# A change to a kernel

A Trainium2 kernel in raw Bass. Each change is traced through the code before it is run; then its result is given, and at the end why.

## The inputs

From the reference program:

~~~python
D_MODEL = 1024
BATCH = 1
SEQ = 512
DEPTH = 1
CHUNK = 64
MEM_LEN = 256
Q_BLOCK = 128
EPS = 1e-6
RET_HEADS = 4
RET_DK = D_MODEL // RET_HEADS
RET_DV = 2 * RET_DK
RET_THETA_BASE = 10000.0
DIFF_HEADS = 8
DIFF_DK = D_MODEL // (2 * DIFF_HEADS)
DIFF_DV = 2 * DIFF_DK
ROPE_THETA = 500000.0
ROT_DIM = DIFF_DK // 4
LAMBDA_INIT_SCALE = 0.1
MEM_HEADS = 4
MEM_DH = D_MODEL // MEM_HEADS
D_FF = 2816
N_BRANCHES = 3
RET_QK_W = RET_HEADS * RET_DK
RET_V_W = RET_HEADS * RET_DV
DIFF_QK_W = DIFF_HEADS * 2 * DIFF_DK
DIFF_V_W = DIFF_HEADS * DIFF_DV
MEM_Q_W = MEM_HEADS * MEM_DH
GATE_W = N_BRANCHES * D_MODEL
IN_SPLITS = (RET_QK_W, RET_QK_W, RET_V_W, RET_V_W, DIFF_QK_W, DIFF_QK_W, DIFF_V_W, MEM_Q_W, GATE_W)
D_IN = int(sum(IN_SPLITS))
IN_OFFSETS = tuple(int(o) for o in np.cumsum(IN_SPLITS)[:-1])
DEPTH_2 = 2
A_HEADS = 4
A_DK = 128
A_DV = 128
CONV_K = 4
B_HEADS = 4
B_DK = 128
B_DV = 128
C_HEADS = 16
C_KV_HEADS = 4
C_GROUP = C_HEADS // C_KV_HEADS
C_HD = 64
def setup_inputs(seed=0):
    out = dict(first_inputs(seed))
    for name, value in second_inputs(seed + 1).items():
        if name != "x":
            out[name + "_2"] = value
    return out
def setup_inputs(seed=0):
    import zlib
    import numpy as np
    out = dict(_drawn_inputs(seed))
    spreads = {}
    factors = {'b_gate': 8.0,
     'mem_norm': 8.0,
     'mem_q_norm': 8.0,
     'mem_k_norm': 8.0,
     'i_bias_b_2': 200.0,
     'diff_q_norm': 7.387,
     'diff_k_norm': 8.0,
     'diff_lambda_q1': 6.206,
     'diff_lambda_k1': 8.0,
     'diff_lambda_q2': 6.114,
     'diff_lambda_k2': 8.0,
     'diff_subln': 6.778,
     'ffn2_norm': 7.231,
     'sinks_c_2': 2.765}
    for name, (base, spread) in spreads.items():
        noise = np.random.default_rng([zlib.crc32(name.encode()), seed]).standard_normal(out[name].shape)
        drawn = base * np.exp(spread * noise) if base else spread * noise
        out[name] = __import__('jax').numpy.asarray(drawn.astype(out[name].dtype))
    for name, factor in factors.items():
        out[name] = (out[name] * factor).astype(out[name].dtype)
    return out
~~~

## The kernel

This version passes the check below. Parts that the changes do not touch are left out, as marked.

~~~python
from contextlib import ExitStack
import math
import numpy as np
import concourse.bass as bass
from concourse import mybir
F32 = mybir.dt.float32
F32R = mybir.dt.float32r
I32 = mybir.dt.int32
ALU = mybir.AluOpType
ACT = mybir.ActivationFunctionType
AX = mybir.AxisListType.X
T = 512
D = 1024
EPS = 1e-6
PT = 4
RR = 4
RS = 6
NTMP = 7
AHEAD = 1
NSLOT = 20
NSM = 640
LAM_INIT = 0.8 - 0.6 * math.exp(-0.3 * 0)
C_ID, C_ONE, C_TRI, C_SWD, C_SWC, C_MD, C_BAND, C_B2, C_INV, C_LV = 0, 128, 256, 384, 512, 640, 768, 1024, 1026, 1032
NCST = C_LV + 7 * 128
def constants():
# ... lines 26 to 48 left out
    c[:, C_INV + 2] = np.tile(cinv, 4)
# ... lines 50 to 63 left out
def _cols(a, n):
    return np.ascontiguousarray(np.asarray(a).reshape(n, 128).T)
def _rep(a, n):
    return np.broadcast_to(np.asarray(a).reshape(1, n), (128, n))
QORDER = [(8 * p + j, 8 * p + 4 + j) for p in range(2) for j in range(4)]
LAMS = ("diff_lambda_q1", "diff_lambda_k1", "diff_lambda_q2", "diff_lambda_k2")
def _bq(i):
    b = np.asarray(i["b_qkv_c_2"]).reshape(-1)
    out = np.zeros((128, 10), np.float32)
    for t, (a, c) in enumerate(QORDER):
        out[0:64, t] = b[64 * a:64 * a + 64]
        out[64:128, t] = b[64 * c:64 * c + 64]
    out[:, 8] = b[1024:1152]
    out[:, 9] = b[1152:1280]
    return out
VEC = [
# ... lines 80 to 84 left out
    ("dq", 1, lambda i: np.tile(np.asarray(i["diff_q_norm"]).reshape(64, 1), (2, 1))),
    ("dk", 1, lambda i: np.tile(np.asarray(i["diff_k_norm"]).reshape(64, 1), (2, 1))),
# ... lines 87 to 105 left out
VOFF = {}
NVEC = 0
# ... lines 108 to 110 left out
KNOWN = {}
class Marks:
    def __init__(self, ctx, nc, known):
        self.ctx, self.nc, self.known = ctx, nc, known
        self.sems, self.count, self.value, self.step = {}, {}, {}, 0
    def sem(self, part):
        if part not in self.sems:
            self.sems[part] = self.ctx.enter_context(self.nc.semaphore(part))
        return self.sems[part]
    def up(self, engine, name, *i, by=1):
        part = engine + "_" + name.partition("_")[0]
        self.count[part] = self.count.get(part, 0) + by
        assert (name, *i) not in self.value, (name, *i)
        self.value[name, *i] = part, self.count[part], self.step
        return self.sem(part), by
    def at(self, name, *i):
        if not self.known:
            return self.sem("any"), 1
        part, count, _ = self.known[name, *i]
        return self.sem(part), count
    def step_of(self, name, *i):
        return self.known[name, *i][2] if self.known else 0
WHOLE = ("n1", "nmix", "nff", "nfin", "na", "nr", "nf0", "nc1", "nf1")
GROUPS = [[0, 1]] + [list(range(g, g + 4)) for g in range(2, 22, 4)]
WG, WU, WD = ("ffn1_w_gate", "ffn2_w_gate"), ("ffn1_w_up", "ffn2_w_up"), ("ffn1_w_down", "ffn2_w_down")
O_RQ, O_RK, O_RV, O_RG, O_DQ, O_DK, O_DV, O_MQ, O_G = 0, 1024, 2048, 4096, 6144, 7168, 8192, 9216, 10240
BOFF = 2056
MQS = (0, 1, 4, 2, 3, 5, 6, 7)
SLOT = [dict(q=0, k=1, v=2, T=3, qd=4, L=5, at=6, U=7, X=8), dict(q=9, k=10, v=11, T=12, qd=13, L=14, at=15, U=16, X=17),
# ... lines 140 to 179 left out
        before = f[:2] if f[0][0] == "r_out" else f[:1]
# ... lines 181 to 237 left out
    def ml(h, first=True):
        return ([("m_q", h), ("m_k", h), ("m_og", h)] if first else []) + [
            ("m_w", h), ("m_sc", h, 0), ("m_sc", h, 1), ("m_sc", h, 2), ("m_sc", h, 3), ("m_nd", h), ("m_f", h), ("m_fin", h)]
# ... lines 241 to 253 left out
def plan_mixout(n, w):
    return [("to", n, m) for m in range(8)]
# ... lines 256 to 288 left out
def plan():
    p = plan_ffn(0) + plan_ret() + plan_diff() + plan_mem() + plan_ffn(1) + plan_ab()
    p += [("o_open", "w_out_ab_2", k) for k in (0, 1, 2, 4, 5, 6, 7, 3)] + [("ple", 0, 0)] + [("to", "nab", m) for m in range(8)]
    p += plan_feed(0, "nab", "nf0", "ns0")
    p += plan_swa() + [("ple", 1, 0)] + [("to", "nco", m) for m in range(8)]
    return p + plan_feed(1, "nco", "nf1", "ns1")
# ... lines 295 to 301 left out
        elif kind in ("nqm", "nkm"):
# ... lines 303 to 309 left out
        elif kind in ("r_fac", "d_t1", "m_f"):
# ... lines 311 to 334 left out
PLAN = split(plan())
LATE = {"vector": {}, "scalar": {}, "gpsimd": {}}
def turns(engine):
    place = {s: n + LATE[engine][s] + math.copysign(0.5, LATE[engine][s]) if s in LATE[engine] else n for n, s in enumerate(PLAN)}
    return sorted((p, min(n, math.floor(p)), s) for n, (s, p) in enumerate(place.items()))
MUL, ADD, SUB, MAX, MIN, POW = ALU.mult, ALU.add, ALU.subtract, ALU.max, ALU.min, ALU.pow
TWO_PI_HI, TWO_PI_MID = 6.28125, float(np.float32(0.0019350051879882812))
TURN = (TWO_PI_HI, TWO_PI_MID, float(2 * math.pi - TWO_PI_HI - TWO_PI_MID))
PI_LO = float(np.float32(3.1415925))
MAGIC = 12582912.0
def program(nc, x_in, mem_in, p_in, pos1, pos2, lam_in, vec_in, cst_in, dm_in, wst, out, total, dry=False):
    blocks = []
    with ExitStack() as ctx:
        sb = lambda n, s, d=F32: ctx.enter_context(nc.sbuf_tensor(n, s, d))
        PS = ctx.enter_context(nc.psum_tensor("PS", [128, 8, 512], F32))
        X = sb("X", [128, 8, T])
        HH, HL = sb("HH", [128, 8, T], F32R), sb("HL", [128, 8, T], F32R)
        AH, AL = sb("AH", [128, 8, T], F32R), sb("AL", [128, 8, T], F32R)
        ACC = sb("ACC", [128, 8, T])
        AR = sb("AR", [128, NSLOT, T])
        RAW = sb("RAW", [128, RR, PT * 128])
        WH, WL = sb("WH", [128, RS, PT * 128], F32R), sb("WL", [128, RS, PT * 128], F32R)
        CST = sb("CST", [128, NCST])
        TAB = sb("TAB", [128, 4, T])
        VC = sb("VC", [128, NVEC])
        TMP = sb("TMP", [128, NTMP, T])
        SM = sb("SM", [128, NSM])
        LAM = sb("LAM", [128, 8])
        RBT = sb("RBT", [128, T + 256])
        RB, RBM = RBT[:, 0:T], RBT[:, T:T + 256]
        SC = sb("SC", [128, 16, 16])
        SR = sb("SR", [128, 4, 16])
        Z = sb("Z", [128, 6, 32])
        marks = Marks(ctx, nc, {} if dry else KNOWN)
        at = marks.at
# ... lines 370 to 378 left out
        x, acc, ar, tmp, tab = [(lambda i, a=a: a[:, i, :]) for a in (X, ACC, AR, TMP, TAB)]
        DM = AR[:, 16:20, :].rearrange("p a t -> p (a t)")
# ... lines 381 to 391 left out
        def small(stage, key, n):
            if (stage, key) not in place:
                place[stage, key] = place.get(stage, 0)
                place[stage] = place[stage, key] + n
                assert place[stage] <= NSM, (stage, key)
            a = place[stage, key]
            return SM[:, a:a + n]
        NORM = {"n1": ("a", 1 / D, 8, 4, 1, 1.0), "nmix": ("b", 1 / D, 8, 4, 1, 1.0), "nmem": ("c", 1 / D, 8, 2, 1, 1.0),
# ... lines 400 to 411 left out
        NORM["nkm"] = ("c", 1 / 256, 4, 2, 4, 1.0)
        def last(n):
            return NORM[n][2] - (1 if (n if isinstance(n, str) else n[0]) in WHOLE else 2)
        def nw(n):
            st, _, _, nt, ncol, _ = NORM[n]
            key = n if isinstance(n, str) else (n[0], n[1] % 2)
            return small(st, key, 3 * nt * ncol).rearrange("p (a c) -> p a c", a=3)
        def nwt(n, a):
            return nw(n)[:, a, :].rearrange("p (t c) -> p t c", t=NORM[n][3])
        def nr(n):
            return nwt(n, 2)
        mem_gain = small("c", "mem_gain", 2)
        mem_scale = small("c", "mem_scale", 16).rearrange("p (t c) -> p t c", t=4)
        def eighth(h):
            return small("b", ("d_eighth", h % 2), 8).rearrange("p (t c) -> p t c", t=4)
        def d_stats(h):
            return small("b", ("d_st", h % 2), 32).rearrange("p (t c) -> p t c", t=4)
        def d_once(h):
            return small("b", ("d_once", h % 2), 4).rearrange("p (t c) -> p t c", c=1)
        def q_scale(h):
            return small("e", ("q_scale", h), 4).rearrange("p (t c) -> p t c", c=1)
        def sq(n, k):
            s, a, b = {"na": (0, 1, 2), "nmem": (6, 0, 1), "nf0": (0, 1, 2), "nf1": (0, 1, 2), "nc1": (0, 1, 2)}.get(n, (6, 4, 5))
            return tmp(s if k == 0 else (a, b)[(k - 1) % 2])
        bank_of, last_out, given, turn, lent = {}, [None] * 8, [0] * 8, [0], {}
        started = []
        def lend(label):
            i = min(range(8), key=lambda b: (marks.step_of(*last_out[b]) if last_out[b] else -1, given[b]))
            turn[0] += 1
            given[i] = turn[0]
            before, last_out[i], bank_of[label] = last_out[i], label, i
            return [before] if before else []
        def psum(*label):
            return PS[:, bank_of[label], :]
        def tensor(e):
            def up(name, *i):
                return marks.up("pe", name, *i)
            def bank(*label):
                for mark in lend(label):
                    e.wait_ge(*at(*mark))
                return PS[:, bank_of[label], :]
            def block(name, l, rows, cols):
                i = len(blocks)
                p, c = i // PT, (i % PT) * 128
                blocks.append((name, l, rows, cols))
                if i % PT == 0:
                    e.wait_ge(*at("panel_hi", p))
                return i, WH[:, p % RS, c:c + 128], WL[:, p % RS, c:c + 128]
            def mm(o, l, r, a, z):
                return e.matmul(o, l, r, start=a, stop=z, skip_group_check=True)
            def mm3(o, w, xh, xl, a, z, need_lo=None):
                i, h, lo = w
                first = mm(o, h, xh, a, False)
                if i % PT == 0 and i:
                    first.then_inc(*up("panel_used", i // PT - 1))
                if need_lo:
                    e.wait_ge(*at(*need_lo))
                mm(o, h, xl, False, False)
                if i % PT == 0:
                    e.wait_ge(*at("panel_lo", i // PT))
                return mm(o, lo, xh, False, z)
            def lin(done, label, name, l, cols, ks, opd="H", need=None, n=T, rows=0, rowlist=None):
                o = bank(*label)[:, 0:n]
                hh, ll = (HH, HL) if opd == "H" else (AH, AL)
                for j, k in enumerate(ks):
                    w = block(name, l, rowlist[j] if rowlist else [(rows + 128 * j, 1, 128)], cols)
                    hi, lo = need(k) if need else (None, None)
                    if hi:
                        e.wait_ge(*at(*hi))
                    z = mm3(o, w, hh[:, k, 0:n], ll[:, k, 0:n], j == 0, j == len(ks) - 1, lo)
                z.then_inc(*up("mm", *done))
            def row_of(outs, k, first, last, tiles, opd, need=None, done=None, rowlist=None):
                hh, ll = (HH, HL) if opd == "H" else (AH, AL)
                for j, (o, (name, l, cols)) in enumerate(zip(outs, tiles)):
                    w = block(name, l, rowlist[k] if rowlist else [(128 * k, 1, 128)], cols)
                    hi, lo = need if need and j == 0 else (None, None)
                    if hi:
                        e.wait_ge(*at(*hi))
                    z = mm3(o, w, hh[:, k, :], ll[:, k, :], first, last, lo)
                if done:
                    z.then_inc(*up("mm", *done))
            def tok_row(outs, k, name, l, col, ncol, opd, first, last, done=None):
                hh, ll = (HH, HL) if opd == "H" else (AH, AL)
                ws = [block(name, l, [(128 * k, 1, 128)], [(col + 128 * j, 1, 128)]) for j in range(ncol // 128)]
# ... lines 496 to 510 left out
            def columns(o, col, q, ind, first, nt=4):
                for t in range(nt):
                    z = mm(o[:, 64 * t + col:64 * t + col + ind.shape[1]], quarter(q, t), ind, first and t == 0, True)
                return z
            def turned(label, done, src, n=4):
                o = bank(*label)
                for t in range(n):
                    z = e.transpose(quarter(o, t), src(t), ident)
                z.then_inc(*up("mm", *done))
            def spread(n, label, done, col=0):
                e.wait_ge(*at("factor", n))
                r = nr(n)
                turned(label, done, lambda t: r[:, t, col:col + 1].to_broadcast([128, 128]), NORM[n][3])
# ... lines 524 to 526 left out
            for marks.step, (kind, *i) in enumerate(PLAN):
                started.append(-(-len(blocks) // PT))
                if kind == "fac":
                    n = i[0]
                    K = NORM[n][2]
                    o = bank("factor", n)
                    e.wait_ge(*at("gathered_fin" if n == "nfin" else "gathered", n, last(n)))
                    z = columns(o, 0, sq(n, 0), one1, True, NORM[n][3])
                    if last(n) < K - 1:
                        e.wait_ge(*at("square", n, K - 1))
                        z = columns(o, 0, sq(n, K - 1), one1, False, NORM[n][3])
                    z.then_inc(*up("mm", "fac", n))
                elif kind == "bc":
# ... lines 540 to 934 left out
                elif kind == "to":
                    n, m = i
                    if m > 2 and n == "nab":
                        lin(("to", n, m), ("mix_out", n, m), "w_out_ab_2", 0, cc(128 * m), range(8), "A")
                    elif m > 2:
                        lin(("to", n, m), ("mix_out", n, m), "w_o_c_2", 0, cc(128 * m), range(8), "A", rowlist=SWA_ROWS)
                elif kind == "grow" and i[0] in ("nab", "nco"):
                    n, k = ({"nab": "nf0", "nco": "nf1"}[i[0]], i[1])
                    lent[n, k] = lend(("lo", n, k))
                elif kind == "pf":
                    l, m = i
                    lin(("pf", l, m), ("ple", l, m), "w_ple_2", l, cc(128 * m), range(2), "H",
                        (lambda k: (("ple_hi", l, m // 4, k), ("ple_lo", l, m // 4, k))) if m % 4 == 0 else None)
                elif kind == "u_open":
                    l, k = i
# ... lines 950 to 962 left out
                    l, g, m = i
                    lin(("d", l, g, m), ("ff_acc", l, g, m), "w_down_2", l, cc(128 * m), [4 * (g % 2) + j for j in range(4)], "A",
                        (lambda k: (("u_hi", l, 4 * g + k % 4), ("u_lo", l, 4 * g + k % 4))) if m == 0 else None, rows=512 * g)
                elif kind == "e_open":
                    l, k = i
                    if k == 0:
                        opened[kind] = [bank("ple_gate", l, m) for m in range(4)]
                    row_of(opened[kind], k, k == 0, k == 7, [("w_ple_gate_2", l, cc(128 * m)) for m in range(4)], "A",
                           (("gate_hi", l, k), ("gate_lo", l, k)), ("e", l, 3) if k == 7 else None)
                elif kind == "e":
                    l, m = i
                    if m > 3:
                        lin(("e", l, m), ("ple_gate", l, m), "w_ple_gate_2", l, cc(128 * m), range(8), "A")
                elif kind == "so":
                    k = i[0]
                    if k == 0:
                        opened[kind] = [bank("sq", u) for u in (8, 9, 0)]
                    row_of(opened[kind], k, k == 0, k == 7, [("w_qkv_c_2", 0, SWA_COLS[u]) for u in (8, 9, 0)], "H",
                           (("hi", "nc1", k), ("lo", "nc1", k)), ("sl", 0) if k == 7 else None)
# ... lines 982 to 1025 left out
        SWA_COLS = [[(64 * a, 1, 64), (64 * c, 1, 64)] for a, c in QORDER] + [[(1024, 1, 128)], [(1152, 1, 128)]]
        SWA_ROWS = [[(64 * a, 1, 64), (64 * c, 1, 64)] for a, c in QORDER]
# ... lines 1028 to 1031 left out
        def vector(e):
            def up(name, *i):
                return marks.up("dve", name, *i)
            def tt(o, a, b, op):
                return e.tensor_tensor(o, a, b, op)
            def ts(o, a, s1, s2, op0, op1=None):
                return e.tensor_scalar(o, a, s1, s2, op0, op1) if op1 is not None else e.tensor_scalar(o, a, s1, None, op0)
            def stt(o, a, s, b, op0, op1):
                return e.scalar_tensor_tensor(out=o, in0=a, scalar=s, in1=b, op0=op0, op1=op1)
            def held(n, a):
                _, _, _, nt, nc_, _ = NORM[n]
                return (psum("d_eighth", n[1]) if n[0] == "nd" else psum("factor", n))[:, 0:64 * nt].rearrange("p (t c) -> p t c", t=nt)[:, :, a * nc_:a * nc_ + nc_]
            def variance(n, done=None):
                mult = NORM[n][1]
                e.wait_ge(*at("mm", *(done or ("fac", n))))
                ts(nwt(n, 0), held(n, 0), mult, EPS, MUL, ADD).then_inc(*up("var", n))
                ts(held(n, 1), held(n, 0), mult, EPS, MUL, ADD).then_inc(*up("var_held", n))
            def scaled_variance(n, pre):
                mult = NORM[n][1]
                e.wait_ge(*at("mm", "fac", n))
                stt(held(n, 2), held(n, 0), mult, pre, MUL, MUL).then_inc(*up("var_once", n))
                e.wait_ge(*at("var_once", n))
                tt(held(n, 2), held(n, 2), pre, MUL).then_inc(*up("var_twice", n))
                e.wait_ge(*at("var_twice", n))
                ts(nwt(n, 0), held(n, 2), EPS, None, ADD).then_inc(*up("var", n))
                ts(held(n, 1), held(n, 2), EPS, None, ADD).then_inc(*up("var_held", n))
# ... lines 1058 to 1073 left out
            def low(n, k, src, w):
                e.wait_ge(*at("hi", n, k))
                stt(HL[:, k, :], src, w, f32(HH[:, k, :]), MUL, SUB).then_inc(*up("lo", n, k))
            def gather(n, k):
                e.wait_ge(*at("square", n, k))
                if k > 1:
                    e.wait_ge(*at("gathered_fin", n, k - 1))
                tt(sq(n, 0), sq(n, 0), sq(n, k), ADD).then_inc(*up("gathered_fin", n, k))
            def masked(h, lv):
                mask = CST[:, C_LV + 128 * lv:C_LV + 128 * lv + 128].unsqueeze(1).to_broadcast([128, 4, 128])
                tt(as4(tmp(5 + h % 2)), as4(slot(h, "L")), mask, MUL).then_inc(*up("masked", h, lv))
# ... lines 1085 to 1093 left out
            for marks.step, _, (kind, *i) in turns("vector"):
                if kind == "fac":
                    n = i[0]
                    if n == "na":
                        e.wait_ge(*at("factor", "nfin"))
                        scaled_variance(n, nr("nfin"))
                    else:
# ... lines 1101 to 1128 left out
                elif kind == "f_open":
                    f, k = i
                    if f == 0:
                        if k == 4:
                            e.wait_ge(*at("cst"))
                        low("n1", k, x(k), vcol("ffn1", k))
                elif kind == "f_up":
                    f, gi, j, m = i
                    q, r = tmp(m % 2), tmp(2 + m % 2)
                    e.wait_ge(*at("mm", *(("f_open", f) if m < 2 else ("gate", f, m))))
                    tt(q, psum("gate", f, m), RB, MUL).then_inc(*up("gate", f, m))
                    if m > 1:
                        e.wait_ge(*at("act_lo", f, m - 2))
# ... lines 1142 to 1506 left out
                elif kind == "LT":
                    h = i[0]
                    L = slot(h, "L")
# ... lines 1510 to 1643 left out
                elif kind == "xs":
                    k = i[0]
                    if k == 0:
                        e.wait_ge(*at("mm", "xs"))
                        e.wait_ge(*at("square", "na", 7))
                    stt(x(k), x(k), vcol("fin", k), psum("x_fin", 7), MUL, MUL).then_inc(*up("x_fin", k))
                elif kind == "grow":
                    n, k = i
                    g = {"nab": 8, "ns0": 24, "nco": 40, "ns1": 56}[n]
                    if k == 0:
                        e.wait_ge(*at("mm", "bc", n))
                        e.wait_ge(*at("square", n, 7))
                    if n in ("nab", "nco"):
                        nf = {"nab": "nf0", "nco": "nf1"}[n]
                        o = new = psum("lo", nf, k)
                        for mark in lent[nf, k]:
                            e.wait_ge(*at(*mark))
                    else:
                        o, new = acc(k), x(k)
                        e.wait_ge(*at("x_kept", {"ns0": "nf0", "ns1": "nf1"}[n], k))
                    stt(o, acc(k), gains(g + k), psum("rb", n), MUL, MUL).then_inc(*up("grown", n, k) if k < 7 else up("rb", n))
                    e.wait_ge(*(at("grown", n, k) if k < 7 else at("rb", n)))
                    tt(new, x(k), o, ADD).then_inc(*up("x_new", n, k))
                elif kind == "hp":
                    n, k = i
                    e.wait_ge(*at("x_new", "nab" if n == "nf0" else "nco", k))
                    low(n, k, psum("lo", n, k), gains({"nf0": 16, "nf1": 48}[n] + k))
                elif kind == "u":
                    l, g, j = i
# ... lines 1673 to 1682 left out
                    else:
                        e.wait_ge(*at("ff_acc", l, g - 1, m))
                        tt(acc(m), acc(m), psum("ff_acc", l, g, m), ADD).then_inc(*up("ff_acc", l, g, m))
                elif kind == "ap":
                    l, k = i
                    e.wait_ge(*at("gate_hi", l, k))
                    tt(AL[:, k, :], x(k), f32(AH[:, k, :]), SUB).then_inc(*up("gate_lo", l, k))
                elif kind == "e":
                    l, m = i
                    q = tmp(3 + m % 2)
                    e.wait_ge(*at("ple_gate", l, m))
                    tt(q, q, ar(m), MUL).then_inc(*up("ple_term", l, m))
                    e.wait_ge(*at("ple_term", l, m))
                    tt(x(m), x(m), q, ADD).then_inc(*up("x_ple", l, m))
                    if l == 0:
                        e.wait_ge(*at("x_ple", l, m))
                        low("nc1", m, x(m), gains(32 + m))
                elif kind == "sq":
                    u = i[0]
                    e.wait_ge(*at("mm", "sl", 0 if u in (8, 9) else u))
                    tt(ar(u), psum("sq", u), RB, MUL).then_inc(*up("sq", u))
                elif kind == "sv":
                    if i[0] == 7:
# ... lines 1706 to 1717 left out
                elif kind == "ss":
# ... lines 1719 to 1742 left out
                    ts(st[:, 2, :], top, -1.0, None, MUL).then_inc(*up("s_neg", n))
                    tt(s4(3), sk, t4, SUB).then_inc(*up("s_sink", n))
                elif kind == "sx":
                    n = i[0]
# ... lines 1747 to 1753 left out
                elif kind == "sc":
                    u = i[0]
                    e.wait_ge(*at("swa_hi", u))
                    tt(AL[:, u, :], psum("swa_lo", u), f32(AH[:, u, :]), SUB).then_inc(*up("swa_lo", u))
        def starts(s):
            n = -(-len(blocks) // PT)
            if PLAN[s][:2] == ("f_open", 0):
                return min(PLAN[s][2] + 3, RS)
            return min(n, started[s + 1] - 1 + RS)
        def scalar(e):
            def up(name, *i):
                return marks.up("act", name, *i)
            def act(o, a, f, bias=None, scale=1.0, accum=None):
                kw = {"scale": scale}
                if bias is not None:
                    kw["bias"] = bias
                if accum is not None:
                    kw["accum_out"] = accum
                return e.activation(o, a, f, **kw)
            def square(n, k, src, scale=1.0):
                nt = NORM[n][3]
                if k > 2:
                    e.wait_ge(*at("gathered_fin" if n == "nfin" else "gathered", n, k - 2))
                act(sq(n, k)[:, 0:128 * nt], src, ACT.Square, scale=scale).then_inc(*up("square", n, k))
            def high(n, k, src, w):
                act(HH[:, k, :], src, ACT.Copy, scale=w).then_inc(*up("hi", n, k))
            gains = lambda i: vcol("gains", i)
            panels = 0
            e.wait_ge(*at("vec"))
            for marks.step, s, (kind, *i) in turns("scalar"):
# ... lines 1784 to 1788 left out
                while panels < starts(s):
                    p = panels
                    e.wait_ge(*at(f"raw{p % RR}", p))
                    if p >= RS:
                        e.wait_ge(*at("panel_used", p - RS))
                    act(WH[:, p % RS, :], RAW[:, p % RR, :], ACT.Copy).then_inc(*up("panel_hi", p))
                    panels += 1
                if kind == "f_up":
# ... lines 1797 to 1802 left out
                    elif j == 0 and f:
                        e.wait_ge(*at("mm", "wo", 7))
                    act(AH[:, 4 * (gi % 2) + j, :], tmp(2 + m % 2), ACT.Copy).then_inc(*up("act_hi", f, m))
                elif kind == "f_down" and i[1] == 5:
                    f, gi, m = i
# ... lines 1808 to 2018 left out
                elif kind == "fin":
                    h = i[0]
                    e.wait_ge(*at("d_out_act", h))
                    act(AH[:, h, :], slot(h, "T"), ACT.Copy).then_inc(*up("ab_hi", h))
                elif kind == "m_og":
                    h = i[0]
                    e.wait_ge(*at("m_og", h))
                    act(acc(6), acc(6), ACT.Sigmoid).then_inc(*up("m_sig", h))
                elif kind == "m_v" and i[1] == 7:
                    p = i[0]
                    e.wait_ge(*at("mm", "m_v", p))
                    e.wait_ge(*(at("mm", "m_num", 1) if p else at("factor", "na")))
                    for t in range(4):
                        act(m_value(t), psum("m_v", p, t)[:, 0:256], ACT.Copy, scale=nr("na")[:, t, 0:1]).then_inc(*up("m_v", p, t))
                elif kind == "m_w":
                    h = i[0]
# ... lines 2035 to 2037 left out
                elif kind == "m_n":
                    h = i[0]
                    e.wait_ge(*at("mm", "m_num", h))
                    if h:
                        e.wait_ge(*at("ab_lo", 3 + h))
                    act(acc(1), psum("m_o", h), ACT.Copy).then_inc(*up("m_o", h))
                    e.wait_ge(*at("m_o", h))
                    act(acc(7), acc(1), ACT.Square).then_inc(*up("m_square", h))
                elif kind == "m_fin":
                    h = i[0]
                    e.wait_ge(*at("m_act", h))
                    act(AH[:, 4 + h, :], acc(1), ACT.Copy).then_inc(*up("ab_hi", 4 + h))
                elif kind == "to":
                    n, m = i
                    e.wait_ge(*at("mm", "to", n, max(m, 2)))
                    if n == "nab":
                        act(acc(m), psum("mix_out", n, m), ACT.Copy).then_inc(*up("mix_out", n, m))
                    else:
                        act(acc(m), psum("mix_out", n, m), ACT.Identity, bias=vcol("bo", m)).then_inc(*up("mix_out", n, m))
                    e.wait_ge(*at("mix_out", n, m))
                    square(n, m, acc(m))
                elif kind == "ple":
# ... lines 2060 to 2064 left out
                    for k in range(2):
                        e.wait_ge(*at(f"p{k}", l, t))
                        act(HH[:, k, :], tmp(2 + k), ACT.Copy).then_inc(*up("ple_hi", l, t, k))
                elif kind == "pf":
                    l, m = i
                    e.wait_ge(*at("mm", "pf", l, m))
                    act(ar(m), psum("ple", l, m), ACT.Copy).then_inc(*up("ple", l, m))
                elif kind == "hp":
                    n, k = i
                    e.wait_ge(*at("x_new", "nab" if n == "nf0" else "nco", k))
                    if k == 0:
                        e.wait_ge(*at("mm", "pf", int(n == "nf1"), 3))
                    act(x(k), psum("lo", n, k), ACT.Copy).then_inc(*up("x_kept", n, k))
                    square(n, k, psum("lo", n, k))
                    high(n, k, psum("lo", n, k), gains({"nf0": 16, "nf1": 48}[n] + k))
                elif kind == "u":
                    l, g, j = i
                    m = 4 * g + j
                    e.wait_ge(*at("relu", l, m))
                    act(tmp(m % 4), tmp(m % 4), ACT.Square).then_inc(*up("relu_sq", l, m))
                    e.wait_ge(*at("relu_sq", l, m))
                    if j == 0 and g > 1:
                        e.wait_ge(*at("mm", "d", l, g - 2, 7))
                    elif m == 0:
                        e.wait_ge(*at("mm", "to", ("nab", "nco")[l], 7))
                    act(AH[:, 4 * (g % 2) + j, :], tmp(m % 4), ACT.Copy).then_inc(*up("u_hi", l, m))
                elif kind == "d" and i[1] == 7:
                    l, g, m = i
                    e.wait_ge(*at("ff_acc", l, g, m))
                    square(("ns0", "ns1")[l], m, acc(m))
                elif kind == "ap":
                    l, k = i
                    e.wait_ge(*at("x_new", ("ns0", "ns1")[l], k))
                    if k == 0:
                        e.wait_ge(*at("mm", "d", l, 7, 7))
                    act(AH[:, k, :], x(k), ACT.Copy).then_inc(*up("gate_hi", l, k))
                elif kind == "e":
                    l, m = i
                    e.wait_ge(*at("mm", "e", l, max(m, 3)))
                    if m > 1:
                        e.wait_ge(*at("x_ple", l, m - 2))
                    act(tmp(3 + m % 2), psum("ple_gate", l, m), ACT.Sigmoid).then_inc(*up("ple_gate", l, m))
                    if l == 0:
                        e.wait_ge(*at("x_ple", l, m))
                        if m == 0:
                            e.wait_ge(*at("mm", "pf", 0, 7))
                        high("nc1", m, x(m), gains(32 + m))
                        square("nc1", m, x(m))
                elif kind == "sq":
                    u = i[0]
                    e.wait_ge(*at("sq", u))
                    act(ar(u), ar(u), ACT.Identity, bias=vcol("bq", u)).then_inc(*up("s_bias", u))
                elif kind == "ss":
                    n = i[0]
# ... lines 2119 to 2123 left out
                elif kind == "st":
                    n, q = i
                    e.wait_ge(*at("mm", "st", n, q))
                    if n > 3 and n % 2 == 0 and q == 0:
                        e.wait_ge(*at("mm", "sp", n // 2 - 2))
                    act(s_pt(n // 2)[:, 2 * (n % 2) + q, :], psum("s_turned", n, q), ACT.Copy).then_inc(*up("s_turned", n, q))
                elif kind == "sp":
                    u = i[0]
                    e.wait_ge(*at("mm", "sp", u))
                    act(AH[:, u, :], psum("swa_lo", u), ACT.Copy).then_inc(*up("swa_hi", u))
        def gpsimd(e):
            def up(name, *i):
                return marks.up("pool", name, *i)
            def tt(o, a, b, op):
                return e.tensor_tensor(o, a, b, op)
            def gather(n, k):
                e.wait_ge(*at("square", n, k))
                if k > 1:
                    e.wait_ge(*at("gathered", n, k - 1))
                w = 128 * NORM[n][3]
                tt(sq(n, 0)[:, 0:w], sq(n, 0)[:, 0:w], sq(n, k)[:, 0:w], ADD).then_inc(*up("gathered", n, k))
            def power(n):
                w, nc_ = nw(n), NORM[n][3] * NORM[n][4]
                e.wait_ge(*at("var", n))
                tt(w[:, 1, :], w[:, 0, :], neghalf.to_broadcast([128, nc_]), POW).then_inc(*up("root", n))
            panels = 0
            e.wait_ge(*at("vec"))
            for marks.step, s, (kind, *i) in turns("gpsimd"):
                while panels < starts(s):
                    p = panels
                    h = WH[:, p % RS, :]
                    e.wait_ge(*at("panel_hi", p))
                    tt(WL[:, p % RS, :], RAW[:, p % RR, :], f32(h), SUB).then_inc(*up("panel_lo", p))
                    panels += 1
                if kind == "fac":
                    power(i[0])
                elif kind in ("r_fac", "d_f", "d_t1", "fk", "fq", "zf", "m_f"):
                    power(({"r_fac": "nr", "d_f": "nd", "d_t1": "nt", "fk": "nk", "fq": "nq", "zf": "no", "m_f": "nml"}[kind], i[0]))
                elif kind in ("nqm", "nkm"):
                    power(kind)
                elif kind == "f_open" and i[0] == 0 and 0 < i[1] <= last("n1"):
                    gather("n1", i[1])
                elif kind == "f_up":
                    f, gi, j, m = i
                    k = 4 * (gi % 2) + j
                    e.wait_ge(*at("act_hi", f, m))
                    tt(AL[:, k, :], tmp(2 + m % 2), f32(AH[:, k, :]), SUB).then_inc(*up("act_lo", f, m))
                elif kind == "f_down" and i[1] == 5 and 0 < i[2] <= last(("nmix", "na")[i[0]]):
                    gather(("nmix", "na")[i[0]], i[2])
# ... lines 2173 to 2182 left out
                elif kind == "r_fin":
                    h = i[0]
                    for m in range(4):
                        k = 4 * (h % 2) + m
                        e.wait_ge(*at("r_hi", h, m))
                        tt(AL[:, k, :], tmp(m), f32(AH[:, k, :]), SUB).then_inc(*up("r_lo", h, m))
                elif kind == "r_out" and i[0] == 3:
                    m = i[1]
# ... lines 2191 to 2201 left out
                elif kind == "d_t2":
                    h = i[0]
                    e.wait_ge(*at("do_hi", h))
                    tt(AL[:, h, :], tmp(6), f32(AH[:, h, :]), SUB).then_inc(*up("do_lo", h))
                elif kind in ("mq", "mk") and i[0] % 2:
                    m = i[0]
# ... lines 2208 to 2215 left out
                elif kind == "fin":
                    h = i[0]
                    e.wait_ge(*at("ab_hi", h))
                    tt(AL[:, h, :], slot(h, "T"), f32(AH[:, h, :]), SUB).then_inc(*up("ab_lo", h))
                elif kind == "m_fin":
                    h = i[0]
                    e.wait_ge(*at("ab_hi", 4 + h))
                    tt(AL[:, 4 + h, :], acc(1), f32(AH[:, 4 + h, :]), SUB).then_inc(*up("ab_lo", 4 + h))
                elif kind == "to" and 0 < i[1] <= last(i[0]):
                    gather(i[0], i[1])
# ... lines 2226 to 2253 left out
            def land(name, *i):
                return marks.up("dma", name, *i, by=16)
# ... lines 2256 to 2259 left out
            def panel(p):
                if p >= RR:
                    e.wait_ge(*at("panel_lo", p - RR))
                e.dma_start(RAW[:, p % RR, :], wst[p]).then_inc(*land(f"raw{p % RR}", p))
# ... lines 2264 to 2327 left out
def _declare(bacc, npan):
    nc = bacc.Bacc("TRN2", target_bir_lowering=False, num_devices=1)
    shapes = {
        "x": ((D, T), F32), "mem": ((D, 256), F32), "p": ((2, 256, T), F32), "pos1": ((128, T), I32),
        "pos2": ((128, T), I32), "lam": ((128, 256), F32), "vec": ((128, NVEC), F32), "cst": ((128, NCST), F32), "dm": ((128, 2048), F32),
        "wst": ((max(npan, 1), 128, PT * 128), F32),
    }
    args = [nc.dram_tensor(f"in_{k}", s, d, kind="ExternalInput").ap() for k, (s, d) in shapes.items()]
    args.append(nc.dram_tensor("out_0", (D, T), F32, kind="ExternalOutput").ap())
    return nc, args
# ... lines 2338 to 2362 left out
~~~

## The check

Each version is built for the chip and then run in the instruction-level simulator with its race detector on. The run must end, and the outputs must be finite and agree with the reference within bounds. A version can fail by a data race, a semaphore race, a deadlock, NaN or inf, wrong values, a read of memory that it has not written, or a refusal by the build. The simulator fills memory that was never written with NaN and refuses most reads of bytes that still belong to an earlier tile.

## Change 1, to the kernel above

~~~diff
--- before.py
+++ after.py
@@ -430,7 +430,13 @@
             return small("b", ("d_once", h % 2), 4).rearrange("p (t c) -> p t c", c=1)
         def q_scale(h):
             return small("e", ("q_scale", h), 4).rearrange("p (t c) -> p t c", c=1)
+        def grown(n, k):
+            return {"nab": ("lo", "nf0", k), "nco": ("lo", "nf1", k), "ns0": ("gate_lo", 0, k), "ns1": ("gate_lo", 1, k)}[n]
+        def added(l, m):
+            return ("x_ple", 1, m) if l else ("lo", "nc1", m)
         def sq(n, k):
+            if n == "n1":
+                return ar(k)
             s, a, b = {"na": (0, 1, 2), "nmem": (6, 0, 1), "nf0": (0, 1, 2), "nf1": (0, 1, 2), "nc1": (0, 1, 2)}.get(n, (6, 4, 5))
             return tmp(s if k == 0 else (a, b)[(k - 1) % 2])
         bank_of, last_out, given, turn, lent = {}, [None] * 8, [0] * 8, [0], {}
@@ -530,7 +536,7 @@
                     n = i[0]
                     K = NORM[n][2]
                     o = bank("factor", n)
-                    e.wait_ge(*at("gathered_fin" if n == "nfin" else "gathered", n, last(n)))
+                    e.wait_ge(*at("gathered_fin" if n in ("nfin", "n1") else "gathered", n, last(n)))
                     z = columns(o, 0, sq(n, 0), one1, True, NORM[n][3])
                     if last(n) < K - 1:
                         e.wait_ge(*at("square", n, K - 1))
@@ -938,9 +944,8 @@
                         lin(("to", n, m), ("mix_out", n, m), "w_out_ab_2", 0, cc(128 * m), range(8), "A")
                     elif m > 2:
                         lin(("to", n, m), ("mix_out", n, m), "w_o_c_2", 0, cc(128 * m), range(8), "A", rowlist=SWA_ROWS)
-                elif kind == "grow" and i[0] in ("nab", "nco"):
-                    n, k = ({"nab": "nf0", "nco": "nf1"}[i[0]], i[1])
-                    lent[n, k] = lend(("lo", n, k))
+                elif kind == "grow":
+                    lent[tuple(i)] = lend(grown(*i))
                 elif kind == "pf":
                     l, m = i
                     lin(("pf", l, m), ("ple", l, m), "w_ple_2", l, cc(128 * m), range(2), "H",
@@ -966,13 +971,13 @@
                 elif kind == "e_open":
                     l, k = i
                     if k == 0:
-                        opened[kind] = [bank("ple_gate", l, m) for m in range(4)]
+                        opened[kind] = [bank(*added(l, m)) for m in range(4)]
                     row_of(opened[kind], k, k == 0, k == 7, [("w_ple_gate_2", l, cc(128 * m)) for m in range(4)], "A",
                            (("gate_hi", l, k), ("gate_lo", l, k)), ("e", l, 3) if k == 7 else None)
                 elif kind == "e":
                     l, m = i
                     if m > 3:
-                        lin(("e", l, m), ("ple_gate", l, m), "w_ple_gate_2", l, cc(128 * m), range(8), "A")
+                        lin(("e", l, m), added(l, m), "w_ple_gate_2", l, cc(128 * m), range(8), "A")
                 elif kind == "so":
                     k = i[0]
                     if k == 0:
@@ -1132,6 +1137,8 @@
                         if k == 4:
                             e.wait_ge(*at("cst"))
                         low("n1", k, x(k), vcol("ffn1", k))
+                        if k:
+                            gather("n1", k)
                 elif kind == "f_up":
                     f, gi, j, m = i
                     q, r = tmp(m % 2), tmp(2 + m % 2)
@@ -1653,17 +1660,14 @@
                     if k == 0:
                         e.wait_ge(*at("mm", "bc", n))
                         e.wait_ge(*at("square", n, 7))
-                    if n in ("nab", "nco"):
-                        nf = {"nab": "nf0", "nco": "nf1"}[n]
-                        o = new = psum("lo", nf, k)
-                        for mark in lent[nf, k]:
-                            e.wait_ge(*at(*mark))
-                    else:
-                        o, new = acc(k), x(k)
-                        e.wait_ge(*at("x_kept", {"ns0": "nf0", "ns1": "nf1"}[n], k))
+                    o = psum(*grown(n, k))
+                    for mark in lent[n, k]:
+                        e.wait_ge(*at(*mark))
+                    if n in ("ns0", "nco", "ns1"):
+                        e.wait_ge(*at("x_kept", {"ns0": "nf0", "nco": "nc1", "ns1": "nf1"}[n], k))
                     stt(o, acc(k), gains(g + k), psum("rb", n), MUL, MUL).then_inc(*up("grown", n, k) if k < 7 else up("rb", n))
                     e.wait_ge(*(at("grown", n, k) if k < 7 else at("rb", n)))
-                    tt(new, x(k), o, ADD).then_inc(*up("x_new", n, k))
+                    tt(o, x(k), o, ADD).then_inc(*up("x_new", n, k))
                 elif kind == "hp":
                     n, k = i
                     e.wait_ge(*at("x_new", "nab" if n == "nf0" else "nco", k))
@@ -1686,17 +1690,18 @@
                 elif kind == "ap":
                     l, k = i
                     e.wait_ge(*at("gate_hi", l, k))
-                    tt(AL[:, k, :], x(k), f32(AH[:, k, :]), SUB).then_inc(*up("gate_lo", l, k))
+                    tt(AL[:, k, :], psum("gate_lo", l, k), f32(AH[:, k, :]), SUB).then_inc(*up("gate_lo", l, k))
                 elif kind == "e":
                     l, m = i
-                    q = tmp(3 + m % 2)
+                    q = psum(*added(l, m))
                     e.wait_ge(*at("ple_gate", l, m))
                     tt(q, q, ar(m), MUL).then_inc(*up("ple_term", l, m))
                     e.wait_ge(*at("ple_term", l, m))
-                    tt(x(m), x(m), q, ADD).then_inc(*up("x_ple", l, m))
+                    e.wait_ge(*at("gate_kept", l, m))
+                    tt(x(m) if l else q, x(m), q, ADD).then_inc(*up("x_ple", l, m))
                     if l == 0:
                         e.wait_ge(*at("x_ple", l, m))
-                        low("nc1", m, x(m), gains(32 + m))
+                        low("nc1", m, q, gains(32 + m))
                 elif kind == "sq":
                     u = i[0]
                     e.wait_ge(*at("mm", "sl", 0 if u in (8, 9) else u))
@@ -1772,7 +1777,7 @@
                 return e.activation(o, a, f, **kw)
             def square(n, k, src, scale=1.0):
                 nt = NORM[n][3]
-                if k > 2:
+                if k > 2 and n != "n1":
                     e.wait_ge(*at("gathered_fin" if n == "nfin" else "gathered", n, k - 2))
                 act(sq(n, k)[:, 0:128 * nt], src, ACT.Square, scale=scale).then_inc(*up("square", n, k))
             def high(n, k, src, w):
@@ -2097,19 +2102,20 @@
                     e.wait_ge(*at("x_new", ("ns0", "ns1")[l], k))
                     if k == 0:
                         e.wait_ge(*at("mm", "d", l, 7, 7))
-                    act(AH[:, k, :], x(k), ACT.Copy).then_inc(*up("gate_hi", l, k))
+                    act(x(k), psum("gate_lo", l, k), ACT.Copy).then_inc(*up("gate_kept", l, k))
+                    act(AH[:, k, :], psum("gate_lo", l, k), ACT.Copy).then_inc(*up("gate_hi", l, k))
                 elif kind == "e":
                     l, m = i
                     e.wait_ge(*at("mm", "e", l, max(m, 3)))
-                    if m > 1:
-                        e.wait_ge(*at("x_ple", l, m - 2))
-                    act(tmp(3 + m % 2), psum("ple_gate", l, m), ACT.Sigmoid).then_inc(*up("ple_gate", l, m))
+                    q = psum(*added(l, m))
+                    act(q, q, ACT.Sigmoid).then_inc(*up("ple_gate", l, m))
                     if l == 0:
                         e.wait_ge(*at("x_ple", l, m))
                         if m == 0:
                             e.wait_ge(*at("mm", "pf", 0, 7))
-                        high("nc1", m, x(m), gains(32 + m))
-                        square("nc1", m, x(m))
+                        act(x(m), q, ACT.Copy).then_inc(*up("x_kept", "nc1", m))
+                        square("nc1", m, q)
+                        high("nc1", m, q, gains(32 + m))
                 elif kind == "sq":
                     u = i[0]
                     e.wait_ge(*at("sq", u))
@@ -2161,8 +2167,6 @@
                     power(({"r_fac": "nr", "d_f": "nd", "d_t1": "nt", "fk": "nk", "fq": "nq", "zf": "no", "m_f": "nml"}[kind], i[0]))
                 elif kind in ("nqm", "nkm"):
                     power(kind)
-                elif kind == "f_open" and i[0] == 0 and 0 < i[1] <= last("n1"):
-                    gather("n1", i[1])
                 elif kind == "f_up":
                     f, gi, j, m = i
                     k = 4 * (gi % 2) + j
~~~

### Trace

1. Hunks, in order.
- `grown` and `added` name PSUM labels; `sq("n1", k)` becomes `ar(k)`.
- Tensor `fac`: n1 waits on `gathered_fin`.
- Tensor `grow`: a bank is lent for all four norms.
- Tensor `e_open`, `e`: bank label becomes `added(l, m)`.
- Vector `f_open`: gathers n1 for k > 0.
- Vector `grow`: always writes PSUM; `x_kept` wait extended to nco.
- Vector `ap`, `e`: read PSUM; new `gate_kept` wait; l = 0 result stays in PSUM.
- Scalar `square`: no slot wait for n1.
- Scalar `ap`, `e`: copy PSUM to `x`; Sigmoid in place; order becomes x_kept, square, high.
- GpSimd n1 gather removed.

2. n1 statistics. Squares go to `ar(0..7)`, one slot each, so dropping the `k - 2` wait loses nothing among them. n1 is in `WHOLE`, so `last("n1")` = 7. Vector raises `gathered_fin` n1 for k = 1..7, each after `square` k and `gathered_fin` k-1. k = 1 waits on `square` 1 only; it follows `low("n1", 0)`, which waits on `hi` n1 0, and the old gather had the same single wait. Tensor `fac` waits on `gathered_fin` n1 7, which exists. The scalar n1 call, `plan_ffn` and other early writers of AR are left out; `DM` uses slots 16:20, clear of 0..7.

3. How `lend` releases. It picks the bank whose `last_out` mark has the earliest step and returns that label as the wait. Is each new label a real mark, raised by the last access?
- `("gate_lo", l, k)`: raised by vector `ap`, after `gate_hi`, which is now scalar's second read of the bank. Both scalar reads are complete by then, given the FIFO queue that the Trainium skill's page "PSUM — Partial Sum Buffer" states for ScalarE. The vector read is last.
- `("x_ple", 1, m)`: raised by the vector add, the last reader of `q`.
- `("lo", "nc1", m)`: raised by `low`, which waits on `hi` nc1 m. `high` now comes after the copy and `square`, so the reorder puts all scalar reads before the vector read.

4. Bank count in `grow` ns0/ns1. Eight banks are wanted for k = 0..7 while `psum("rb", n)` stays live until the mark `rb` at k = 7. If all eight `grow` steps ran before any `ap`, k = 7 would find only the rb bank, whose release is raised by that very `stt`. The order is in `plan_feed`, left out. The printed lines put the `rb` mark at grow k = 7 and the `gate_lo` marks at `ap`; `lend` takes the earliest step, so with `ap` k placed before `grow` 7 for some k, that bank wins over rb. `e_open` 0 takes four more banks: rb, four gates, leaving three for `gate_lo`. `e_open` k needs `gate_hi` k and `gate_lo` k, which suggests interleaving per k, under which three rotate: grow k waits on `gate_lo` k-3 or later, raised by vector earlier. The count fits only under such an order, which cannot be confirmed.

5. Longer hold of the gate banks. For l = 0 the four banks of `e_open` were released by scalar's `ple_gate`; now by `lo` nc1 m in vector `e` m. `lend` at `e_open` 0 could pick a `gate_lo` bank of a later step only if none earlier exists. With `step_of` the gate labels have the `e` steps, later than every `ap`, so `grow` does not select them while a `gate_lo` or older bank is present. Tensor `e` m = 4..7 lends at step e m: all `gate_lo` banks and rb are released by then, so m = 4 waits on a mark independent of `e`.

6. `so` rows for l = 0. `so` 0 takes three banks and waits on `hi`/`lo` nc1 0. If interleaved with `e`, live banks at `so` 0 are gates 1..3 plus three, within eight. `lo` nc1 m depends on `mm e`, `ple_gate`, `x_ple`, `hi`; none depends on `so`.

7. Cross-engine order on the gate bank, m = 0, l = 0: matmuls → `mm e 0 3` → scalar Sigmoid in place → `ple_gate` → vector multiply by `ar(0)` → `ple_term` → vector add → `x_ple` → scalar copy, square, high → `hi` → vector `low`. Each change of engine has a wait. m = 5 waits on `mm e 0 5`; m = 7 likewise. The removed `x_ple` m-2 wait protected `tmp(3 + m % 2)`, which `e` no longer uses.

8. Operand legality. `tt(q, q, ar(m))`, `tt(q, x(m), q)`, `tt(o, x(k), o)` and `tt(AL, psum, AH)` each have one PSUM tensor input; `stt(o, acc(k), gains, psum("rb"))` too. All PSUM writes are F32, full [128, 512], one bank. GpSimd gets no PSUM operand. The next matmul on such a bank uses `start` on its first instruction, so engine-written data is overwritten.

9. `x(k)` chain. Vector `grow` ns0 reads `x(k)` after `x_kept` nf0 k, then raises `x_new`. Scalar `ap` waits on `x_new` and writes `x(k)` (`gate_kept`). Vector `e` waits on `gate_kept` before reading `x(m)`. For l = 0 scalar overwrites `x(m)` after `x_ple`, and after its own `gate_kept` write transitively through that mark. `grow` nco reads `x(k)` after `x_kept` nc1 k, a new mark raised for m = 0..7. For l = 1 vector writes `x(m)` after `gate_kept` and raises `x_ple` 1 m, as before. Readers of `x` in `plan_swa` code that is left out would need `x_kept` nc1; the printed ones use `HH`/`HL`.

10. `acc(k)`. `grow` ns no longer writes it, which removes a write. `square(ns, m, acc(m))` only reads it.

11. Scratch `tmp(0..2)` for nc1 and `HH`. `square` nc1 keeps its `gathered` k-2 wait. `high` nc1 0 still follows `mm pf 0 7`. Moving `square` ahead of `high` makes `hi` m wait for the gather of m-2, which needs only `square` m-2, already issued. That gather is left out. No cycle appears.

12. Semaphores. `gate_kept` shares `act_gate` with `gate_hi`, `x_kept` uses `act_x`, `gathered_fin` n1 shares `dve_gathered` with nfin. Each counter is raised by one engine in program order. `KNOWN` holds the counts from the dry run; `ap` k gives 2k+1 and 2k+2 above the base. `bank_of` labels are set by `tensor` and looked up under the same tuples: `psum(*grown("ns0", k))` equals `psum("gate_lo", 0, k)`, and `lent[tuple(i)]` matches `lent[n, k]`. Any left-out wait on `("gathered", "n1", ·)` would be a missing key; the printed users were all changed.

13. Weighing. No printed line gives a certain fault. The open risks are a bank-lending deadlock in `grow` ns0/ns1 (step 4, depends on `plan_feed`) and an early AR or `x` access in hidden code (steps 2, 9). The riskiest new access is scalar's read and vector's read of the shared `gate_lo`/`lo nc1` bank, closed by `e.wait_ge(*at("gate_hi", l, k))` and the `hi` wait in `low`. The forecast is a pass.

Verdict before the run: it passes the check (chance of passing: 66 in 100).

### Result

The version passed the check.

## Why change 1 passed

A near version failed with a data race:

~~~text
PsumBankConflict: PSUM bank conflict (core 0): DVE READ(PS) and the earlier Activation READ(PS) both use PSUM bank 1, partitions 0-31, and nothing orders them: the earlier instruction is Activation instruction #1316 and engine DVE is only synchronized with Activation instructions through #1314.
Prior Instruction I-26752 : ACT Activation out=[dt.float32@TMP_set:[[3584, 128], [1, 512]]] in=[dt.float32@PS_set+512:[[4096, 128], [1, 512]], 0, 1, 0] func=ActivationFunctionType.Square  update:S[act_square]++1
[cut]
~~~

From that version to this one (the hunks that bear on the fault; 6 others are left out):

~~~diff
--- before.py
+++ after.py
@@ -2080,7 +2080,7 @@
                     if k == 0:
                         e.wait_ge(*at("mm", "pf", int(n == "nf1"), 3))
-                    high(n, k, psum("lo", n, k), gains({"nf0": 16, "nf1": 48}[n] + k))
                     act(x(k), psum("lo", n, k), ACT.Copy).then_inc(*up("x_kept", n, k))
                     square(n, k, psum("lo", n, k))
+                    high(n, k, psum("lo", n, k), gains({"nf0": 16, "nf1": 48}[n] + k))
                 elif kind == "u":
                     l, g, j = i
@@ -2103,6 +2103,6 @@
                     if k == 0:
                         e.wait_ge(*at("mm", "d", l, 7, 7))
+                    act(x(k), psum("gate_lo", l, k), ACT.Copy).then_inc(*up("gate_kept", l, k))
                     act(AH[:, k, :], psum("gate_lo", l, k), ACT.Copy).then_inc(*up("gate_hi", l, k))
-                    act(x(k), psum("gate_lo", l, k), ACT.Copy).then_inc(*up("gate_kept", l, k))
                 elif kind == "e":
                     l, m = i
@@ -2114,7 +2114,7 @@
                         if m == 0:
                             e.wait_ge(*at("mm", "pf", 0, 7))
-                        high("nc1", m, q, gains(32 + m))
                         act(x(m), q, ACT.Copy).then_inc(*up("x_kept", "nc1", m))
                         square("nc1", m, q)
+                        high("nc1", m, q, gains(32 + m))
                 elif kind == "sq":
                     u = i[0]
~~~

The change leaves results in PSUM banks that ScalarE and VectorE both read. The Trainium skill's page "PSUM — Partial Sum Buffer" gives the rule: two engines on one bank × quadrant collide, even when both only read. The message applies the same rule.

The passing version puts the instruction whose mark VectorE awaits last among ScalarE's reads. In `e`, `high("nc1", m, q, gains(32 + m))` follows the `x_kept` copy and `square`, and `low` waits on `hi`. In `ap`, `gate_hi` follows `gate_kept`.

The near version issues `high`, copy, `square`. VectorE is synchronized through #1314 and the Square is #1316, two later, which fits that order. Its output starts `TMP` (row 3584 = 7 × 512), so it is `tmp(0)`, k = 0; `PS_set+512` is bank 1. The message does not name the norm. The pair is likely `square` and `low` in `hp` for nf0, which should come before `e`. Change 1 leaves `hp` alone, where `high` already stands last. The near version has the same order in `e` and, with `gate_hi` first, in `ap`; a failure there alone is not run.

The message counts a mark as covering earlier ScalarE instructions. The skill states a strict FIFO queue, and the pass settles nothing about the chip.

The trace in hindsight. The forecast was right. Step 3 decided it: `gate_hi` and `hi` nc1 come from ScalarE's last read of the bank, and VectorE waits on them.

Step 11 is false in "needs only `square` m-2": the printed `gather` also waits on `gathered` m-3 when m > 3. That adds no cycle.

Steps 4 and 6 guessed the interleaving in left-out plan code. Steps 2, 9 and 11 rested partly on left-out lines. The pass settles, for the simulator, the bank-lending deadlock of step 4 and the hidden AR and `x` accesses of steps 2 and 9.

To carry over. When a change makes ScalarE and VectorE read the same PSUM bank × quadrant, check that the mark the second engine waits on is raised by the first engine's last access to that bank before the second engine's, plain reads included, by a later compute instruction or drain of the first engine, or by another engine after it waited for such a mark.
